# A change to a kernel

A Trainium2 kernel in raw Bass. Each change is traced through the code before it is run; then its result is given, and at the end why.

## The inputs

From the reference program:

~~~python
D_MODEL = 1024
BATCH = 1
SEQ = 256
DEPTH = 2
GRID_W = 64
CTX_LEN = 256
HEAD_DIM = 64
A_HEADS = 4
A_VDIM = 2 * HEAD_DIM
A_WIDTH = A_HEADS * A_VDIM
B_HEADS = 8
B_KV_HEADS = 2
B_REP = B_HEADS // B_KV_HEADS
B_WIDTH = B_HEADS * HEAD_DIM
A_Q_COLS = A_HEADS * 2 * HEAD_DIM
A_K_COLS = A_HEADS * 2 * HEAD_DIM
A_V_COLS = A_WIDTH
B_Q_COLS = B_HEADS * HEAD_DIM
B_K_COLS = B_KV_HEADS * HEAD_DIM
B_V_COLS = B_KV_HEADS * HEAD_DIM
IN_COLS = A_Q_COLS + A_K_COLS + A_V_COLS + B_Q_COLS + B_K_COLS + B_V_COLS
IN_SPLITS = (A_Q_COLS,
             A_Q_COLS + A_K_COLS,
             A_Q_COLS + A_K_COLS + A_V_COLS,
             A_Q_COLS + A_K_COLS + A_V_COLS + B_Q_COLS,
             A_Q_COLS + A_K_COLS + A_V_COLS + B_Q_COLS + B_K_COLS)
MIX_WIDTH = A_WIDTH + B_WIDTH
CONV_WIDTH = 3
MLP_HIDDEN = 4 * D_MODEL
ROPE_THETA = 10000.0
ROPE_FREQS = HEAD_DIM // 4
Q_BLOCK = 128
N_EVEN = (DEPTH + 1) // 2
N_ODD = DEPTH // 2
N_MOD = 6
EPS = 1e-6
DEPTH_2 = 1
def setup_inputs(seed=0):
    out = dict(first_inputs(seed))
    for name, value in second_inputs(seed + 1).items():
        if name != "x":
            out[name + "_2"] = value
    return out
def setup_inputs(seed=0):
    import zlib
    import numpy as np
    out = dict(_drawn_inputs(seed))
    spreads = {}
    factors = {'diff_lambda': 8.0,
     'diff_subln_g': 8.0,
     'q_norm_g': 8.0,
     'k_norm_g': 8.0,
     'conv_b': 8.0,
     'moba_q_gain_2': 5.832,
     'moba_k_gain_2': 4.59,
     'ffn_norm_g_2': 8.0,
     'peer_w_q_2': 3.982,
     'peer_sub_keys_2': 3.956,
     'peer_u_2': 4.364,
     'peer_v_2': 3.966}
    for name, (base, spread) in spreads.items():
        noise = np.random.default_rng([zlib.crc32(name.encode()), seed]).standard_normal(out[name].shape)
        drawn = base * np.exp(spread * noise) if base else spread * noise
        out[name] = __import__('jax').numpy.asarray(drawn.astype(out[name].dtype))
    for name, factor in factors.items():
        out[name] = (out[name] * factor).astype(out[name].dtype)
    return out
~~~

## The kernel

This version passes the check below. Parts that the changes do not touch are left out, as marked.

~~~python
from contextlib import ExitStack, contextmanager
import numpy as np
import concourse.bass as bass
from concourse import mybir
F32 = mybir.dt.float32
F32R = mybir.dt.float32r
U32 = mybir.dt.uint32
ALU = mybir.AluOpType
ACT = mybir.ActivationFunctionType
AX_X = mybir.AxisListType.X
P = 128
T = 256
# ... lines 13 to 16 left out
UNIT = 1024
# ... lines 18 to 24 left out
HID_TILES = 4 * D // P
# ... lines 26 to 31 left out
ADA_UNITS = 48
EARLY_ADA = 8
ASIDE = 2 * ADA_UNITS - 2 * EARLY_ADA
# ... lines 35 to 42 left out
ASIDE_PER_MAP = [2, 1] * 8
ASIDE_FRONT = sum(ASIDE_PER_PROJ)
ASIDE_MLP = 24
PAIRED = 16
ASIDE_FROM = 8
# ... lines 48 to 52 left out
    here, after = PROJ_TILES[n], (PROJ_TILES + [None])[n + 1]
# ... lines 54 to 56 left out
STAGES = [("ada0", EARLY_ADA), ("proj", N_PROJ), ("attn_out", 8), ("mlp0", 64),
          ("conv_in", 24), ("conv_out", 8), ("mlp1", 64), ("in2_qk", 16), ("in2_v", 8), ("in2_gates", 28),
          ("ret_out", 8), ("moba_out", 4), ("out2", 8), ("peer_q", 16), ("peer_keys", 2),
          ("peer_u", N_EXP), ("peer_v", N_EXP)]
FIRST_UNIT = {}
N_UNITS = 0
for _name, _n in STAGES:
    FIRST_UNIT[_name] = N_UNITS
# ... lines 65 to 69 left out
SPLIT_STAGES = ("attn_out", "mlp0", "conv_in", "conv_out", "mlp1",
# ... lines 71 to 93 left out
ASIDE_DONE = sum(ASIDE_PER_MAP) + ASIDE_FRONT
def column_of(k):
    return ASIDE_ORDER[k if k < PAIRED_FROM else k + PAIRED]
# ... lines 97 to 121 left out
class Count:
    def __init__(self):
        self.n, self.i, self.per = 0, None, 0
    def add(self, k=1):
        self.n += k
        return self.now()
    def now(self):
        return self.n if self.i is None else self.i * self.per + self.n
# ... lines 130 to 140 left out
def build(nc, stream, x_t, x_rows, ctx_t, params, consts, decay, lam_in, rel_bias, onehot, dist_mask, scale_w, aside_w, c_rows, ln_rows,
          bias_rows, gate_cols, out):
    with ExitStack() as ctx:
# ... lines 144 to 200 left out
        hid = area(14848, 4, T)
# ... lines 202 to 204 left out
        h_hi_1, h_hi_2, h_hi_3 = h_part("arena", 10752), h_part("arena", 19456), h_part("late")
# ... lines 206 to 213 left out
        h_parts_1, h_parts_2, h_parts_3 = h_parts("arena", 10752), h_parts("arena", 19456), h_parts("late", 0)
# ... lines 215 to 327 left out
        aside_done = sem("aside_done")
# ... lines 329 to 386 left out
        mark = {}
        def at_trip(i, per, value):
            return value if i is None else i * per + value
        def unit_hi(act, u, i=None):
            s = u % RING
            act.wait_ge(landed[s], at_trip(i, 16 * TRIP // RING, 16 * (u // RING + 1)))
            act.activation(ring_hi[:, s, :], ring[:, s, :], ACT.Copy).then_inc(hi_ready, 1)
        def unit_lo(eng, u, i=None):
            s = u % RING
            eng.wait_ge(hi_ready, at_trip(i, TRIP, SPLIT_NO[u]))
            eng.tensor_tensor(ring_lo[:, s, :], ring[:, s, :], ring_hi[:, s, :],
                              ALU.subtract).then_inc(lo_ready[s], 1)
        block = ctx.enter_context(nc.Block())
        @block.tensor
        def _(pe):
            fills = [Count() for _ in range(8)]
            n_squared = Count()
# ... lines 404 to 430 left out
            def h_tile(u, h_hi, bank, i=None):
                w_hi, w_lo = split_unit(u, i)
                start_fill(bank)
                for w, x in ((w_hi, h_hi), (w_hi, h_lo), (w_lo, h_hi)):
                    if w is w_lo:
                        wait_unit_lo(u, i)
                    for kc in range(KC):
                        begin = w is w_hi and x is h_hi and kc == 0
                        m = pe.matmul(ps[:, bank, 0:T], w[:, kc * P:(kc + 1) * P], x[:, kc, :], start=begin,
                                      stop=w is w_lo and kc == KC - 1)
                        if begin:
                            m.then_inc(units_begun, 1)
                m.then_inc(full[bank], 1)
                fills[bank].add()
            def h_pair_tile(u, parts, h_hi, bank, i=None):
                w_hi, w_lo = split_unit(u, i)
                start_fill(bank)
                for kc in range(KC):
                    m = pe.matmul(ps[:, bank, :], w_hi[:, kc * P:(kc + 1) * P], parts[kc], start=kc == 0, stop=False,
                                  skip_group_check=True)
                    if kc == 0:
                        m.then_inc(units_begun, 1)
                wait_unit_lo(u, i)
                for kc in range(KC):
                    m = pe.matmul(ps[:, bank, 0:T], w_lo[:, kc * P:(kc + 1) * P], h_hi[:, kc, :], start=False,
                                  stop=kc == KC - 1, skip_group_check=True)
                m.then_inc(full[bank], 1)
                fills[bank].add()
# ... lines 459 to 462 left out
            n_norm = Count()
# ... lines 464 to 529 left out
            def turn_rows():
                def turn(tt, order):
# ... lines 532 to 541 left out
                    mark["turned", n_norm.n, tt] = [fills[b].n for b in range(8)]
                rows = [fills[b].n for b in range(4)]
                mark["rows", n_norm.n] = rows
# ... lines 545 to 698 left out
            n_attn, n_qk = Count(), Count()
# ... lines 700 to 777 left out
            for m in range(MAPS + 3):
# ... lines 779 to 802 left out
                            pe.wait_ge(emptied[3], values_at[0])
                            pe.wait_ge(emptied[7], values_at[1])
                        values_a(hd - 8)
                if 2 <= m < MAPS + 2:
                    b = 4 + m % 2
                    pe.wait_ge(attn_ready, n_attn.add())
                    start_fill(b)
                    for kt in range(4):
                        t = pe.transpose(ps[:, b, kt * P:(kt + 1) * P], attn[:, m % 2, kt * P:(kt + 1) * P],
                                         const("ident"))
                    t.then_inc(full[b], 1)
                    fills[b].add()
                    mark["map_turned", m - 2] = fills[b].n
                if m == MAPS:
                    head_o_squares(0)
                if m == MAPS + 2:
                    spread_o_roots(0)
            def parts_tile(parts, x_hi, x_lo, col, bank, u, begin):
                w_hi, w_lo = parts
                start_fill(bank)
                n_kc = x_hi.shape[1]
                for w, x in ((w_hi, x_hi), (w_hi, x_lo), (w_lo, x_hi)):
                    if w is w_lo:
                        wait_unit_lo(u)
                    for kc in range(n_kc):
                        first = w is w_hi and x is x_hi and kc == 0
                        m = pe.matmul(ps[:, bank, 0:T], w[:, col(kc):col(kc) + P], x[:, kc, :], start=first,
                                      stop=w is w_lo and kc == n_kc - 1)
                        if first and begin:
                            m.then_inc(units_begun, 1)
                m.then_inc(full[bank], 1)
                fills[bank].add()
            def out_rows(stage, x_hi, x_lo, order, ready_at):
                def ready(kc):
                    return lambda: pe.wait_ge(tile_ready, ready_at(kc))
                for b in range(4):
                    start_fill(b)
                for n in range(KC - GROUP):
                    kc = order[n]
                    rows_unit(FIRST_UNIT[stage] + n, x_hi[:, kc, :], x_lo[:, kc, :], ready(kc), lambda: None, first=n == 0)
                    if stage == "attn_out" and n == 1:
                        head_o_squares(1)
                    if stage == "attn_out" and n == 2:
                        spread_o_roots(1)
                last = order[KC - GROUP:]
                rows_group(FIRST_UNIT[stage] + KC - GROUP, [x_hi[:, kc, :] for kc in last], [x_lo[:, kc, :] for kc in last],
                           [ready(kc) for kc in last], [lambda: None] * GROUP)
            out_rows("attn_out", mix_hi, mix_lo, MIX_ORDER, lambda kc: MIX_TILES_AT[kc])
            n_hid = Count()
            def mlp(l):
                u0 = FIRST_UNIT[f"mlp{l}"]
                def hid_waits():
                    n = n_hid.add()
                    return (lambda: pe.wait_ge(hid_hi_ready, n)), (lambda: pe.wait_ge(hid_lo_ready, n))
# ... lines 857 to 866 stand in the diff
                    h_tile(u0 + j, h_hi_1, 4 + j % 2)
                for b in range(4):
                    start_fill(b)
                for j in range(4):
                    down_up(j)
                with rolled(pe, 6, [(fills[4], 2), (fills[5], 2), (n_hid, 4)]) as i:
                    for j in range(4, 8):
                        down_up(j, i)
                waits = [hid_waits() for _ in range(GROUP)]
                rows_group(u0 + 60, [hid_hi[:, j, :] for j in range(4)], [hid_lo[:, j, :] for j in range(4)],
                           [w[0] for w in waits], [w[1] for w in waits])
            def h_tiles(stage, n_tiles, h_hi, parts=None):
                u = FIRST_UNIT[stage]
                first_tiles(u, h_hi)
                mark["first", stage] = (fills[4].n, fills[5].n)
                for n in range(2, n_tiles):
                    if parts is None:
                        h_tile(u + n, h_hi, 4 + n % 2)
                    else:
                        h_pair_tile(u + n, parts, h_hi, 4 + n % 2)
            turn_rows()
            mlp(0)
            turn_rows()
            h_tiles("conv_in", 8, h_hi_1)
            turn_gates(1)
            with rolled(pe, 2, [(fills[4], 4), (fills[5], 4)]) as i:
                for n in range(8, 16):
                    h_tile(FIRST_UNIT["conv_in"] + n, h_hi_1, 4 + n % 2, i)
            mark["conv_gb"] = (fills[4].n, fills[5].n)
            out_rows("conv_out", conv_hi, conv_lo, range(KC), lambda kc: 6 + kc + 1)
            turn_rows()
            mlp(1)
            turn_rows()
            h_tiles("in2_qk", 16, h_hi_2, h_parts_2)
            u = FIRST_UNIT["in2_v"]
            for v in range(2):
                h_v_units(u, h_hi_2, 2 * v)
                u += 4
            pe.wait_ge(emptied[4], fills[4].now())
            pe.wait_ge(emptied[5], fills[5].now())
            pe.wait_ge(squared, n_squared.add())
            def gate_tile(n, bank=None):
                if 8 <= n < 16:
                    h_pair_tile(gate_at(n), h_parts_2, h_hi_2, 4 + n % 2)
                else:
                    h_tile(gate_at(n), h_hi_2, 4 + n % 2 if bank is None else bank)
            def mean_columns(means, n):
                start_fill(6)
                for q in range(2 * KC):
                    m = pe.matmul(ps[:, 6, n * q:n * (q + 1)], sq[:, q // 2, q % 2 * P:(q % 2 + 1) * P], means, start=True,
                                  stop=True)
                m.then_inc(full[6], 1)
                fills[6].add()
            def spread_columns(f, group, heads):
# ... lines 921 to 939 left out
            mark["gates"] = (fills[4].n, fills[5].n)
# ... lines 941 to 1010 left out
            mark["ret_out"] = (fills[4].n, fills[5].n)
# ... lines 1012 to 1017 left out
            mark["moba_out"] = (fills[4].n, fills[5].n)
# ... lines 1019 to 1037 left out
            def peer_u_tile(n, i=None):
                h_tile(FIRST_UNIT["peer_u"] + n, h_hi_3, 4 + n % 2, i)
# ... lines 1040 to 1053 left out
            mark["ungated"] = (fills[4].n, fills[5].n)
            def token_gates(g):
# ... lines 1056 to 1063 left out
                mark["group", g] = [fills[b].n for b in range(4)]
# ... lines 1065 to 1073 left out
            mark["experts"] = [fills[b].n + 1 for b in range(4)]
# ... lines 1075 to 1100 left out
        def _(act):
            drains = {4: Count(), 5: Count()}
            steps = Count()
# ... lines 1104 to 1142 left out
            n_var = Count()
# ... lines 1144 to 1157 left out
            def aside_load(k):
                s = k % ASIDE_SLOTS
                if k >= ASIDE_SLOTS:
                    act.wait_ge(aside_done, k - ASIDE_SLOTS + 1)
                act.dma_start(aside[s], aside_w[k if k < PAIRED_FROM else k + PAIRED]).then_inc(aside_in[s], 16)
# ... lines 1163 to 1167 left out
            def paired_sum(k):
# ... lines 1169 to 1172 left out
                if k + ASIDE_SLOTS < PAIRED:
# ... lines 1174 to 1183 left out
            def norm_rows(r):
                for k in range(2):
                    act.dma_start(ln_at[r % 2][:, k, :], on_all(ln_rows, 2 * r + k)).then_inc(ln_rows_in[r], 16)
            act.wait_ge(lam_sum, 1)
            act.activation(lam2, lam2, ACT.Exp).then_inc(act_step, 1)
            for k in range(ASIDE_SLOTS - 1):
                aside_load(k)
            act.wait_ge(row_ready, 1)
            aside_load(ASIDE_SLOTS - 1)
            for n in range(FRONT_PROJ):
# ... lines 1194 to 1204 left out
                for k in aside_after(n):
                    aside_load(k + ASIDE_SLOTS)
            for k in range(ASIDE_SLOTS):
                paired_load(k)
            n_nmax = Count()
# ... lines 1210 to 1247 left out
            for m in range(MAPS + 2):
# ... lines 1249 to 1257 left out
                if m < B_MAPS:
                    for k in aside_at_map(m):
                        if k + ASIDE_SLOTS < ASIDE_DONE:
                            aside_load(k + ASIDE_SLOTS)
                    if m >= 1:
                        paired_sum(m - 1)
                if m == B_MAPS:
                    paired_sum(PAIRED - 1)
# ... lines 1266 to 1268 left out
                if m == B_MAPS + 1:
                    act.wait_ge(paired_done, PAIRED)
                    act.dma_start(resid[:, :, :], x_rows.rearrange("t p d -> p t d")).then_inc(x_rows_in, 16)
                    norm_rows(0)
# ... lines 1273 to 1276 left out
                if m >= MAPS:
                    unit_hi(act, FIRST_UNIT["attn_out"] + m - MAPS)
            unit_hi(act, FIRST_UNIT["attn_out"] + 2)
            o_squares(1)
            unit_hi(act, FIRST_UNIT["attn_out"] + 3)
            roots(4)
            for n in range(4, KC):
                unit_hi(act, FIRST_UNIT["attn_out"] + n)
            n_centred = Count()
            n_norm, n_stat, n_scale, n_square = Count(), Count(), Count(), Count()
# ... lines 1287 to 1313 left out
            def norm_to_h(scale, bias_, h_hi, u_next, rms=False):
# ... lines 1315 to 1317 left out
                        act.wait_ge(x_ready, 4 * (r - 3) + 2 * tt + half + 1)
                        square_sum(tt, half)
                    def keep(tt):
                        for half in range(2):
                            act.activation(resid[:, tt, half * 512:(half + 1) * 512], ps[:, 2 * tt + half, :], ACT.Copy)
                    if r == 3:
                        deviation(0)
                    for half in range(2):
                        square_half(0, half)
                    root_of_sums(0, root_ps[0])
                    keep(0)
                    if r == 3:
                        deviation(1)
                else:
                    if r:
                        act.wait_ge(resid_done, r)
                    deviation(0)
                act.wait_ge(scale_ready, n_scale.add())
                for half in range(2):
                    scaled_row(0, half, not rms)
                def high_parts(tt, ks):
                    full_at = mark["turned", r, tt]
                    for kc in ks:
                        b = TURN_BANKS[kc // 2]
                        if kc % 2 == 0:
                            act.wait_ge(full[b], full_at[b])
                        m = to_features(h_hi[:, kc, tt * P:(tt + 1) * P], turn_ps[kc][:, tt * P:(tt + 1) * P], kc, scale, bias_)
                        if tt == 1:
                            m.then_inc(h_act, 1)
                        elif kc % 2 == 1:
                            m.then_inc(emptied[b], 1)
                if rms:
                    if r > 3:
                        square_half(1, 0)
                    high_parts(0, range(RMS_ACT_TILES))
                    if r == 3:
                        square_half(1, 0)
                    square_half(1, 1)
                    root_of_sums(1, root_ps[1])
                else:
                    high_parts(0, range(2))
                    deviation(1)
                    high_parts(0, (4, 5))
                act.wait_ge(scale_ready, n_scale.add())
                scaled_row(1, 1, not rms)
                if not rms:
                    high_parts(0, (2, 3))
                high_parts(1, range(4, KC))
                act.wait_ge(h_act, 2 + 4 * r + 4)
                if bias_ is not None:
                    for kc in range(4, KC):
                        m = to_features(turn_ps[kc], turn_ps[kc], kc, scale, bias_)
                    m.then_inc(affine, 1)
                if rms:
# ... lines 1372 to 1377 stand in the diff
                    b = 4 + j % 2
                    act.wait_ge(full[b], drains[b].add())
                    act.activation(hid[:, j % 4, :], ps[:, b, 0:T], ACT.Relu).then_inc(emptied[b], 1)
# ... lines 1381 to 1400 stand in the diff
                    act.activation(hid[:, j % 4, :], hid[:, j % 4, :], ACT.Relu).then_inc(relu_done, 1)
                    act.wait_ge(relu_done, n_relu.add())
                    act.activation(hid2[:, j % 4, :], hid[:, j % 4, :], ACT.Square).then_inc(hid_ready, 1)
                for j in range(3):
                    hidden(j)
                    unit_hi(act, u0 + 3 + j)
                hidden(3)
                unit_hi(act, u0 + 6)
                unit_hi(act, u0 + 7)
                for j in range(4, 7):
# ... lines 1411 to 1416 stand in the diff
                        unit_hi(act, u0 + 2 * j + 1, i)
                        summed_hidden(j)
                summed_hidden(31)
                unit_hi(act, u0 + 62)
                unit_hi(act, u0 + 63)
            def first_hi(stage):
                for n in range(2):
                    unit_hi(act, FIRST_UNIT[stage] + n)
            def split_and_drain(stage, n, dst, func=ACT.Copy, i=None, ahead=True):
                if ahead:
                    unit_hi(act, FIRST_UNIT[stage] + n + 2, i)
                drain(4 + n % 2, dst, func)
            norm_to_h(gs, bs, h_hi_1, FIRST_UNIT["mlp0"])
            mlp(0)
            norm_to_h(gs, bs, h_hi_1, FIRST_UNIT["conv_in"])
            act.wait_ge(resid_done, 1)
            norm_rows(2)
            for n in range(24):
                if n == 12:
                    gates_out(1)
                if n == 16:
                    gate_rows(1)
                if n == 20:
                    act.wait_ge(row_out, 16)
                    toeplitz = bass.AP(bias_rows.tensor, bias_rows.offset, [[1, P], [DIST, 8], [1, T]])
                    act.dma_start(bias, toeplitz).then_inc(bias_in, 16)
                if n % 3 != 1:
                    split_and_drain("conv_in", n, conv_z[:, n % 3 * 8 + n // 3, :])
                else:
                    unit_hi(act, FIRST_UNIT["conv_in"] + n + 2)
                    drains[4 + n % 2].add()
            for n in range(2, KC):
                unit_hi(act, FIRST_UNIT["conv_out"] + n)
            act.wait_ge(resid_done, 2)
            norm_rows(3)
            norm_to_h(gs, bs, h_hi_1, FIRST_UNIT["mlp1"])
            mlp(1)
            norm_to_h(param("mix_g", 0, 8), None, h_hi_2, FIRST_UNIT["in2_qk"], rms=True)
            act.dma_start(dec, decay).then_inc(dec_in, 16)
            for n in range(2):
                split_and_drain("in2_qk", n, zz[:, n, :])
            for n in range(2, 16):
                unit_hi(act, FIRST_UNIT["in2_qk"] + n + 2)
                drains[4 + n % 2].add()
            act.wait_ge(emptied[4], drains[4].now())
            act.wait_ge(emptied[5], drains[5].now())
            act.activation(sq, zz[:, 8:16, :], ACT.Square).then_inc(squared, 1)
            for n in range(2, 8):
                unit_hi(act, FIRST_UNIT["in2_v"] + n)
            first_hi("in2_gates")
            def gate_drain(n, func=ACT.Copy, bank=None):
                if n < 22:
                    unit_hi(act, FIRST_UNIT["in2_gates"] + n + 2 if n < 8 else gate_at(n + 2))
# ... lines 1470 to 1476 left out
            for n in range(2, 4):
                unit_hi(act, LATE_V + n)
            for n in range(8, 10):
                unit_hi(act, gate_at(n))
# ... lines 1481 to 1502 left out
            def beside(m):
# ... lines 1504 to 1510 left out
                if m in (15, 16):
                    unit_hi(act, FIRST_UNIT["ret_out"] + m - 15)
            attention(16, exp_m, evac_m, beside)
            for k, c in enumerate((slice(24, 32), slice(32, 40))):
                act.activation(zz[:, c, :], zz[:, c, :], ACT.Sigmoid).then_inc(gate_exp, 1)
                if k == 0:
                    for n in range(2, 4):
                        unit_hi(act, FIRST_UNIT["ret_out"] + n)
            for n in range(4, KC):
                unit_hi(act, FIRST_UNIT["ret_out"] + n)
            for n in range(4):
                unit_hi(act, FIRST_UNIT["moba_out"] + n)
            for b in (4, 5):
                drains[b].add(KC)
            for n in range(KC):
                unit_hi(act, FIRST_UNIT["out2"] + n)
# ... lines 1527 to 1529 left out
            for n in range(2, 16):
                if n < 14:
                    unit_hi(act, FIRST_UNIT["peer_q"] + n + 2)
# ... lines 1533 to 1542 left out
            def expert_hi(e, i=None, row=None):
                if e >= 3:
                    unit_hi(act, FIRST_UNIT["peer_v"] + e, i)
                act.activation(e_hi[:, e % 4, :], act_e[:, e if row is None else row, :], ACT.Copy).then_inc(e_hi_ready, 1)
            for k in range(GATED_UNITS):
# ... lines 1548 to 1550 left out
                unit_hi(act, FIRST_UNIT["peer_u"] + n + 2)
                for g in groups_before(k):
                    low, high = HOT_BANKS[g % 2]
                    act.wait_ge(full[low], mark["group", g][low])
                    act.wait_ge(full[high], mark["group", g][high])
                    if g >= 2:
                        act.wait_ge(emptied[low], mark["group", g - 2][low])
# ... lines 1558 to 1569 left out
            unit_hi(act, FIRST_UNIT["peer_v"] + 2)
# ... lines 1571 to 1581 left out
        def _(dve):
            steps = Count()
            reads = {b: Count() for b in (0, 1, 2, 3, 6, 7)}
# ... lines 1585 to 1593 left out
            n_rstd = Count()
# ... lines 1595 to 1612 left out
            def aside_column(k):
                s = k % ASIDE_SLOTS
                l, at_col = column_of(k)
                dve.wait_ge(aside_in[s], 16 * (k // ASIDE_SLOTS + 1))
                dve.scalar_tensor_tensor(out=aside[s], in0=aside[s], scalar=1.0, in1=c_all, op0=ALU.mult, op1=ALU.mult,
                                         accum_out=mod[l][:, at_col, 0:1]).then_inc(aside_done, 1)
            def add_bias(l, at_col, n, done, paired_too=0):
                dve.wait_ge(aside_done, done)
# ... lines 1621 to 1729 left out
            for n in range(FRONT_PROJ):
# ... lines 1731 to 1752 left out
                for k in aside_after(n):
                    aside_column(k)
            dve.wait_ge(emptied[6], reads[6].n)
            n_exp, n_at = Count(), Count()
# ... lines 1757 to 1810 left out
            n_tile = Count()
# ... lines 1812 to 1833 left out
            for m in range(MAPS + 3):
# ... lines 1835 to 1842 left out
                elif B_MAPS < m <= MAPS:
                    if m == MAPS:
                        dve.wait_ge(full[4 + (m - 3) % 2], mark["map_turned", m - 3])
# ... lines 1846 to 1863 left out
                if m < B_MAPS:
                    for k in aside_at_map(m):
                        aside_column(k)
# ... lines 1867 to 1883 left out
            def wait_branch(name):
                dve.wait_ge(emptied[4], mark[name][0])
                dve.wait_ge(emptied[5], mark[name][1])
# ... lines 1887 to 1894 left out
            n_cent, n_norm, n_dev, n_x = Count(), Count(), Count(), Count()
# ... lines 1896 to 1940 left out
            n_scale, n_stat = Count(), Count()
# ... lines 1942 to 1945 left out
            def high_parts_of_row0(scale, bias_, h_hi, first):
                full_at = mark["turned", n_norm.n, 0]
# ... lines 1948 to 1954 left out
            def to_h(scale, bias_, h_hi):
                r = n_norm.n
                full_at = mark["turned", r, 1]
# ... lines 1958 to 1964 left out
                dve.wait_ge(h_dve, 2 + 4 * r + 4)
                if bias_ is not None:
                    for kc in range(4):
                        step(features(turn_ps[kc], turn_ps[kc], kc, scale, bias_))
                    settle()
                for q, b in enumerate(TURN_BANKS):
                    if q == 2:
                        dve.wait_ge(h_act, 2 + 4 * r + 4)
                        if bias_ is not None:
                            dve.wait_ge(affine, r + 1)
                    if bias_ is not None:
                        dve.tensor_tensor(h_lo[:, 2 * q:2 * q + 2, :], ps[:, b, :].rearrange("p (a b) -> p a b", a=2),
                                          h_hi[:, 2 * q:2 * q + 2, :], ALU.subtract).then_inc(emptied[b], 1)
                    else:
                        for kc in (2 * q, 2 * q + 1):
                            m = dve.scalar_tensor_tensor(out=h_lo[:, kc, :], in0=turn_ps[kc], scalar=scale[:, kc:kc + 1],
                                                         in1=h_hi[:, kc, :], op0=ALU.mult, op1=ALU.subtract)
                        m.then_inc(emptied[b], 1)
                n_norm.add()
            def layer_norm(gate):
                summed_row(0, 0, gate)
                summed_row(0, 1, gate)
                mean_of_row0()
                summed_row(1, 0, gate)
                scale_of_row(0)
                summed_row(1, 1, gate)
                variance_of_row1()
                scale_of_row(1)
                dve.tensor_scalar(halves(xn, 1, 0), ps[:, 2, :], row_scale[:, 1:2], row_shift[:, 1:2], ALU.mult,
                                  ALU.add).then_inc(emptied[2], 1)
                high_parts_of_row0(gs, bs, h_hi_1, ACT_TILES)
                to_h(gs, bs, h_hi_1)
            def scaled_x(tt):
                return dve.tensor_scalar(halves(xn, 1, 0), ps[:, 2, :], row_scale[:, 1:2], None, ALU.mult)
            def rms_norm(x_of, g, h_hi, between=None):
                gain = param(g, 0, 8)
                x_of(0, 0)
                x_of(0, 1)
                if between is not None:
                    between()
                x_of(1, 0)
                if between is None:
                    scale_of_row(0, shifted=False)
                x_of(1, 1)
                high_parts_of_row0(gain, None, h_hi, RMS_ACT_TILES)
                scale_of_row(1, shifted=False)
                scaled_x(1).then_inc(emptied[2], 1)
                to_h(gain, None, h_hi)
            n_hid = Count()
            def sum_of_halves(dst, b, fill, i=None, per=0):
                dve.wait_ge(full[b], at_trip(i, per, fill))
                dve.tensor_reduce(dst, ps[:, b, :].rearrange("p (a t) -> p t a", a=2), AX_X, ALU.add).then_inc(emptied[b], 1)
            def summed_tiles(stage, dst, n_tiles):
# ... lines 2018 to 2027 stand in the diff
                    dve.wait_ge(hid_hi_ready, n_hid.now())
                    dve.tensor_tensor(hid_lo[:, j % 4, :], hid2[:, j % 4, :], hid_hi[:, j % 4, :],
                                      ALU.subtract).then_inc(hid_lo_ready, 1)
# ... lines 2031 to 2048 stand in the diff
                for j in range(4, 7):
# ... lines 2050 to 2055 stand in the diff
                        hidden(j)
                        up_sum(j + 1, i)
                hidden(31)
                unit_lo(dve, u0 + 62)
                unit_lo(dve, u0 + 63)
            unit_lo(dve, FIRST_UNIT["attn_out"] + KC - 1)
            dve.wait_ge(x_rows_in, 16)
            step(add_bias(0, SH2, 2 * KC, ASIDE_DONE, PAIRED))
            settle()
# ... lines 2065 to 2071 stand in the diff
            dve.wait_ge(resid_done, 1)
            layer_norm(g_rows[0][:, 1, :])
            step(dve.memset(conv_u[:, :, 0:1], 0.0))
            step(dve.memset(conv_u[:, :, T + 1:T + 2], 0.0))
            settle()
            def conv_bank(n):
                return 4 + n % 2, mark["conv_gb"][n % 2] - 12 + n // 2 + 1
            step(add_bias(1, G1, KC, ASIDE - PAIRED, PAIRED))
            add_bias(1, G2, KC, ASIDE - PAIRED).then_inc(gate_column, 1)
            for kc in range(KC):
                if kc == 0:
                    unit_lo(dve, FIRST_UNIT["conv_in"] + 2)
                if kc == 3:
                    gates_turned(1)
                b, fill = conv_bank(3 * kc)
                dve.wait_ge(emptied[b], fill)
                b, fill = conv_bank(3 * kc + 1)
                dve.wait_ge(full[b], fill)
                dve.tensor_tensor(conv_u[:, kc, 1:T + 1], ps[:, b, 0:T], conv_z[:, kc, :],
                                  ALU.mult).then_inc(emptied[b], 1)
                dve.wait_ge(emptied[b], fill)
                if kc < KC - 1:
                    unit_lo(dve, FIRST_UNIT["conv_in"] + 3 * kc + 3)
                y_ps = ps[:, 6 + kc % 2, 0:T]
                step(dve.tensor_scalar(y_ps, conv_u[:, kc, 0:T], param("conv_w", kc), param("conv_b", kc),
                                       ALU.mult, ALU.add))
                for tap in (1, 2):
                    settle()
                    step(dve.scalar_tensor_tensor(out=y_ps, in0=conv_u[:, kc, tap:tap + T],
                                                  scalar=param("conv_w", 8 * tap + kc), in1=y_ps,
                                                  op0=ALU.mult, op1=ALU.add))
                settle()
                b, fill = conv_bank(3 * kc + 2)
                dve.wait_ge(emptied[b], fill)
                step(dve.tensor_tensor(y_ps, y_ps, conv_z[:, 16 + kc, :], ALU.mult))
                settle()
                split_tile(y_ps, conv_hi[:, kc, :], conv_lo[:, kc, :])
            unit_lo(dve, FIRST_UNIT["conv_out"] + KC - 1)
            step(add_bias(1, SH2, 2 * KC, ASIDE - PAIRED))
            settle()
            fold(2, 1, SC2, SH2)
# ... lines 2113 to 2119 stand in the diff
                b = 2 * tt + half
                c = slice(half * 512, (half + 1) * 512)
                step(dve.scalar_tensor_tensor(out=ps[:, b, :], in0=ps[:, b, :], scalar=mean_var[:, tt, 0:1],
                                              in1=ln_at[1][:, 0, c], op0=ALU.subtract if tt else ALU.add, op1=ALU.mult))
                settle()
                dve.scalar_tensor_tensor(out=ps[:, b, :], in0=ps[:, b, :], scalar=row_scale[:, tt:tt + 1],
                                         in1=ln_at[1][:, 1, c], op0=ALU.mult, op1=ALU.add).then_inc(x_ready, 1)
                dve.wait_ge(x_ready, n_x.add())
            gate = g_rows[1][:, 1, :]
            summed_row(0, 0, gate)
            summed_row(0, 1, gate)
            mean_of_row0()
            summed_row(1, 0, gate)
            scale_of_row(0, shifted=False, signal=False)
            def second_row():
                summed_row(1, 1, gate)
                scale_of_row(0, shifted=False)
                variance_of_row1()
                scale_of_row(1, shifted=False, signal=False)
            rms_norm(block1_x, "mix_g", h_hi_2, second_row)
            summed_tiles("in2_qk", zz, 16)
            for v in range(2):
                for tt in range(2):
                    b = 2 * v + tt
                    filled(b)
                    dve.tensor_copy(rv[:, tt, 512 * v:512 * (v + 1)], ps[:, b, :]).then_inc(emptied[b], 1)
            flat_z = zz.rearrange("p a b -> p (a b)")
            def column_roots(k, n):
                inverse_root(k, n)
                dve.sem_inc(rstd_ready, 1)
            heads = variance(6, 32)
            rope(7, zz[:, 0:2, :], 2, "cos_1d", "sin_1d")
            column_roots(heads, 32)
            for f in range(1, 4):
                rope(7 - f % 2, zz[:, 2 * f:2 * f + 2, :], 2, "cos_1d", "sin_1d")
            dve.sem_inc(qk_ready, 1)
            for f in range(4):
                dst = flat_z[:, 2048 + 512 * f:2048 + 512 * (f + 1)]
                b = 2 + f % 2
                filled(b)
                dve.scalar_tensor_tensor(out=dst, in0=dst, scalar=mqg if f < 2 else param("mk_g"), in1=ps[:, b, :],
                                         op0=ALU.mult, op1=ALU.mult).then_inc(emptied[b], 1)
            dve.wait_ge(dec_in, 16)
            def ret_copy(hd):
                b = 6 + hd % 2
                filled(b)
                dve.tensor_copy(ret[:, hd, :], ps[:, b, 0:T]).then_inc(emptied[b], 1)
            for hd in range(8):
                b = hd % 4
                filled(b)
                dve.tensor_tensor(sdec[:, hd % 2, :], ps[:, b, 0:DEC], dec[:, hd, :], ALU.mult).then_inc(sdec_ready, 1)
                dve.wait_ge(sdec_ready, hd + 1)
                dve.sem_inc(emptied[b], 1)
                if hd >= 1:
# ... lines 2174 to 2187 left out
            def summed_gate(n):
                sum_of_halves(zz[:, 16 + n, :], 4 + n % 2, mark["gates"][n % 2] + 2 + (n - 8) // 2)
# ... lines 2190 to 2246 left out
            def branch_bank(name, n):
                return 4 + n % 2, mark[name][n % 2] - 4 + n // 2 + 1
# ... lines 2249 to 2254 left out
            for n in range(KC):
                b, fill = branch_bank("moba_out", n)
                dve.wait_ge(full[b], fill)
                if n == 0:
                    for q in (4, 5):
                        dve.wait_ge(emptied[q], mark["ret_out"][q - 4])
# ... lines 2261 to 2272 left out
            unit_lo(dve, FIRST_UNIT["out2"] + KC - 1)
# ... lines 2274 to 2368 left out
            def gate_tokens(g, units):
# ... lines 2370 to 2376 left out
                dve.wait_ge(emptied[low], mark["group", g][low])
                dve.sem_inc(emptied[high], 1)
            n_u = [Count(), Count()]
            n_u[0].n, n_u[1].n = mark["ungated"]
            def gate_unit(k):
# ... lines 2382 to 2386 left out
                dve.wait_ge(emptied[b], mark["group", last_group][b])
# ... lines 2388 to 2395 left out
            def expert_lo(e, i=None, row=None):
# ... lines 2397 to 2399 left out
                if e % 2 == 0:
                    unit_lo(dve, FIRST_UNIT["peer_v"] + e, i)
            for k in range(GATED_UNITS):
                for g in groups_before(k):
                    for b in HOT_BANKS[g % 2]:
                        dve.wait_ge(full[b], mark["group", g][b])
# ... lines 2406 to 2419 left out
            for tt in range(2):
                for half in range(2):
                    b = 2 * tt + half
                    dve.wait_ge(full[b], mark["experts"][b])
# ... lines 2424 to 2426 left out
        def _(pool):
            def units_lo(stage, trips, which=range(TRIP)):
                with pool.Fori(0, trips) as i:
                    for n in which:
                        unit_lo(pool, FIRST_UNIT[stage] + n, i)
# ... lines 2432 to 2437 left out
            for k in range(PAIRED):
# ... lines 2439 to 2441 left out
            n_pool = Count()
            def residual(r):
                after = mark["rows", r]
# ... lines 2445 to 2462 left out
            def first_parts(stage):
                for n in range(2):
# ... lines 2465 to 2467 left out
                    unit_lo(pool, u)
            def mlp_lo(l, r):
                u0 = FIRST_UNIT[f"mlp{l}"]
# ... lines 2471 to 2473 left out
                first_parts(f"mlp{l}")
                for n in (5, 7):
                    unit_lo(pool, u0 + n)
                    piece()
                for n in (9, 11, 13, 15, 17, 19):
                    unit_lo(pool, u0 + n)
                    piece()
                with pool.Fori(0, 5) as i:
                    for n in odd:
                        unit_lo(pool, u0 + 20 + n, i)
                unit_lo(pool, u0 + 61)
            for n in range(KC - 1):
                unit_lo(pool, FIRST_UNIT["attn_out"] + n)
# ... lines 2487 to 2489 left out
            for n in range(3, 24):
                if n % 3:
                    unit_lo(pool, FIRST_UNIT["conv_in"] + n)
                if n % 3 == 2 or n == 4:
                    next(pieces)
            for n in range(KC - 1):
                unit_lo(pool, FIRST_UNIT["conv_out"] + n)
            mlp_lo(1, 2)
            first_parts("in2_qk")
            for n in range(2, 8):
                unit_lo(pool, FIRST_UNIT["in2_qk"] + n)
            with pool.Fori(0, 5) as i:
                for n in range(8, 16):
                    unit_lo(pool, FIRST_UNIT["in2_qk"] + n, i)
            for n in range(20, 24):
                unit_lo(pool, gate_at(n))
            units_lo("ret_out", 1)
            for n in range(4):
                unit_lo(pool, FIRST_UNIT["moba_out"] + n)
            for n in range(KC - 1):
                unit_lo(pool, FIRST_UNIT["out2"] + n)
            first_parts("peer_q")
            for n in range(2, 16):
                unit_lo(pool, FIRST_UNIT["peer_q"] + n)
# ... lines 2514 to 2578 left out
def _units(a):
# ... lines 2580 to 2583 left out
    def mlp(w1, w2):
        up, down = tiles(w1), w2.reshape(HID_TILES, P, UNIT)
        body = np.stack([down[:-GROUP], up[GROUP:]], axis=1).reshape(-1, P, UNIT)
        return [up[:GROUP], body, down[-GROUP:]]
# ... lines 2588 to 2600 left out
    return [
        wide(a["ada_w"][0])[:EARLY_ADA], proj,
        rows(np.concatenate([wo[:512], wo_b]))[list(MIX_ORDER)], *mlp(a["mlp_w1"][0], a["mlp_w2"][0]),
        np.stack([tiles(gate_c), tiles(xv), tiles(gate_b)], axis=1).reshape(-1, P, UNIT), rows(a["conv_w_out"][0]), *mlp(a["mlp_w1"][1], a["mlp_w2"][1]),
# ... lines 2605 to 2658 left out
~~~

## The check

Each version is built for the chip and then run in the instruction-level simulator with its race detector on. The run must end, and the outputs must be finite and agree with the reference within bounds. A version can fail by a data race, a semaphore race, a deadlock, NaN or inf, wrong values, a read of memory that it has not written, or a refusal by the build. The simulator fills memory that was never written with NaN and refuses most reads of bytes that still belong to an earlier tile.

## Change 1, to the kernel above

~~~diff
--- before.py
+++ after.py
@@ -857,10 +857,7 @@
                 def down_up(j, i=None):
                     wait_hi, wait_lo = hid_waits()
                     rows_unit(u0 + 4 + 2 * j, hid_hi[:, j % 4, :], hid_lo[:, j % 4, :], wait_hi, wait_lo, i, first=j == 0)
-                    if l == 0:
-                        h_tile(u0 + 5 + 2 * j, h_hi_1, 4 + j % 2, i)
-                    else:
-                        h_pair_tile(u0 + 5 + 2 * j, h_parts_1, h_hi_1, 4 + j % 2, i)
+                    h_pair_tile(u0 + 5 + 2 * j, h_parts_1, h_hi_1, 4 + j % 2, i)
                 first_tiles(u0, h_hi_1)
                 mark["up", l] = (fills[4].n, fills[5].n)
                 for j in range(2, 4):
@@ -1372,6 +1369,7 @@
                     keep(1)
                 act.wait_ge(hi_ready, SPLIT_NO[u_next + 1])
                 n_norm.add()
+            n_relu = Count()
             def mlp(l):
                 u0 = FIRST_UNIT[f"mlp{l}"]
                 def hidden(j):
@@ -1381,20 +1379,6 @@
                     act.wait_ge(emptied[b], drains[b].now())
                     act.activation(hid2[:, j % 4, :], hid[:, j % 4, :], ACT.Square).then_inc(hid_ready, 1)
                 unit_hi(act, u0 + 2)
-                if l == 0:
-                    for j in range(31):
-                        hidden(j)
-                        for n in ((3 + j,) if j < 3 else (2 * j, 2 * j + 1)):
-                            unit_hi(act, u0 + n)
-                        if 0 <= j - ASIDE_FROM + 2 < ASIDE_MLP:
-                            aside_load(ASIDE_DONE + j - ASIDE_FROM + 2)
-                    hidden(31)
-                    unit_hi(act, u0 + 62)
-                    unit_hi(act, u0 + 63)
-                    act.wait_ge(aside_done, ASIDE - PAIRED)
-                    norm_rows(1)
-                    return
-                n_relu = Count()
                 def summed_hidden(j):
                     b = 4 + j % 2
                     act.wait_ge(emptied[b], drains[b].add())
@@ -1411,6 +1395,19 @@
                     unit_hi(act, u0 + 2 * j)
                     unit_hi(act, u0 + 2 * j + 1)
                     summed_hidden(j)
+                if l == 0:
+                    for j in range(7, 31):
+                        unit_hi(act, u0 + 2 * j)
+                        unit_hi(act, u0 + 2 * j + 1)
+                        summed_hidden(j)
+                        if 0 <= j - ASIDE_FROM + 2 < ASIDE_MLP:
+                            aside_load(ASIDE_DONE + j - ASIDE_FROM + 2)
+                    summed_hidden(31)
+                    unit_hi(act, u0 + 62)
+                    unit_hi(act, u0 + 63)
+                    act.wait_ge(aside_done, ASIDE - PAIRED)
+                    norm_rows(1)
+                    return
                 with rolled(act, 6, [(drains[4], 2), (drains[5], 2), (n_relu, 4)]) as i:
                     for j in range(7, 11):
                         unit_hi(act, u0 + 2 * j, i)
@@ -2018,10 +2015,11 @@
                 first = mark["first", stage]
                 for n in range(2, n_tiles):
                     sum_of_halves(dst[:, n, :], 4 + n % 2, first[n % 2] + n // 2)
-            def split_hidden(u0):
+            def split_hidden(l):
+                u0 = FIRST_UNIT[f"mlp{l}"]
                 def up_sum(j, i=None):
                     b = j % 2
-                    sum_of_halves(hid[:, j % 4, :], 4 + b, mark["up", 1][b] + j // 2, i, 2)
+                    sum_of_halves(hid[:, j % 4, :], 4 + b, mark["up", l][b] + j // 2, i, 2)
                 def hidden(j):
                     dve.wait_ge(hid_ready, n_hid.add())
                     dve.tensor_copy(hid_hi[:, j % 4, :], hid2[:, j % 4, :]).then_inc(hid_hi_ready, 1)
@@ -2031,18 +2029,6 @@
                 for j in range(3):
                     unit_lo(dve, u0 + 2 + j)
                     hidden(j)
-                if u0 == FIRST_UNIT["mlp0"]:
-                    for j in range(3, 31):
-                        hidden(j)
-                        unit_lo(dve, u0 + 2 * j)
-                        if 0 <= j - ASIDE_FROM < ASIDE_MLP:
-                            aside_column(ASIDE_DONE + j - ASIDE_FROM)
-                    hidden(31)
-                    if 31 - ASIDE_FROM < ASIDE_MLP:
-                        aside_column(ASIDE_DONE + 31 - ASIDE_FROM)
-                    unit_lo(dve, u0 + 62)
-                    unit_lo(dve, u0 + 63)
-                    return
                 hidden(3)
                 unit_lo(dve, u0 + 6)
                 up_sum(4)
@@ -2050,6 +2036,18 @@
                     unit_lo(dve, u0 + 2 * j)
                     hidden(j)
                     up_sum(j + 1)
+                if l == 0:
+                    for j in range(7, 31):
+                        unit_lo(dve, u0 + 2 * j)
+                        hidden(j)
+                        up_sum(j + 1)
+                        if 0 <= j - ASIDE_FROM < ASIDE_MLP:
+                            aside_column(ASIDE_DONE + j - ASIDE_FROM)
+                    hidden(31)
+                    aside_column(ASIDE_DONE + 31 - ASIDE_FROM)
+                    unit_lo(dve, u0 + 62)
+                    unit_lo(dve, u0 + 63)
+                    return
                 with rolled(dve, 6, [(n_hid, 4)]) as i:
                     for j in range(7, 11):
                         unit_lo(dve, u0 + 2 * j, i)
@@ -2065,7 +2063,7 @@
             fold(0, 0, SC2, SH2)
             dve.wait_ge(gate_rows_in[0], 16)
             layer_norm(g_rows[0][:, 0, :])
-            split_hidden(FIRST_UNIT["mlp0"])
+            split_hidden(0)
             step(add_bias(1, SH1, 2 * KC, ASIDE - PAIRED))
             settle()
             fold(1, 1, SC1, SH1)
@@ -2113,7 +2111,7 @@
             dve.wait_ge(gate_rows_in[1], 16)
             dve.wait_ge(resid_done, 2)
             layer_norm(g_rows[1][:, 0, :])
-            split_hidden(FIRST_UNIT["mlp1"])
+            split_hidden(1)
             dve.wait_ge(resid_done, 3)
             dve.wait_ge(ln_rows_in[3], 32)
             def block1_x(tt, half):
~~~

### Trace

1. Hunks in order.
 - PE `down_up`: the `l == 0` branch with `h_tile` goes; both layers call `h_pair_tile` with `h_parts_1`, banks 4/5, 512 columns wide.
 - ACT: `n_relu = Count()` moves out of `mlp`; it counts `relu_done`.
 - ACT `mlp`: the old layer 0 loop over `range(31)` goes, with its `hidden`, `unit_hi`, `aside_load`, its wait on `aside_done` and `norm_rows(1)`.
 - ACT `mlp`: a new layer 0 loop, `range(7, 31)`, after the shared j = 4..6 loop, with `summed_hidden` and `aside_load`.
 - DVE `split_hidden(l)`: takes the layer; the fill number comes from `mark["up", l]`.
 - DVE: the old layer 0 loop, `range(3, 31)` with `aside_column`, goes.
 - DVE: a new layer 0 loop, `range(7, 31)`, with `up_sum` and `aside_column`, then a tail.
 - Two call sites pass 0 and 1.

2. PE. `h_pair_tile` multiplies `w_hi` by `parts[kc]` over the whole bank with `start=kc == 0`, then adds `w_lo` times `h_hi` to columns 0:256. Columns 256:512 therefore hold the `w_hi` by low-part product, provided `parts[kc]` pairs high with low; its definition is left out. Does layer 0 fill `h_parts_1`? `layer_norm` calls `to_h(gs, bs, h_hi_1)` before both MLPs, and the printed `h_lo` writes are common to both, so layer 0 prepares the same bytes. A 512-column fp32 output is one 2 KiB bank, which the Trainium skill gives as the limit of one matmul output. `start_fill`, `units_begun`, `full[bank]` and `fills[bank]` each advance as in `h_tile`, so the counts hold.

3. Bank handover. The old drain was ACT `activation(... Relu).then_inc(emptied[b], 1)`. Now tiles j = 0..3 still use `hidden`, and tiles 4..31 are drained by DVE: `tensor_reduce(...).then_inc(emptied[b], 1)` after `full[b]`. It remains one increment per fill. ACT's `summed_hidden(j)` waits `emptied[b]` at `drains[b].add()`, so it reads `hid` after the reduction. For j = 4, `mark["up", 0][0] + 2`: the mark follows tiles 0 and 1, so the mark stands for tile 0 in bank 4, tile 2 is +1 and tile 4 is +2. For j = 31 in bank 5, `mark + 15`; bank 5 holds tiles 1, 3, ..., 31, and tile 31 is 15 after tile 1. The fill numbers agree.

4. `hid` reuse. `up_sum(4)` rewrites `hid` slot 0. Has ACT finished squaring tile 0? DVE ran `hidden(0)`, whose `wait_ge(hid_ready, n_hid.add())` follows that Square's increment. In the loop, `hidden(j)` precedes `up_sum(j + 1)`; tile j - 3, the previous holder of slot (j + 1) % 4, was waited for three tiles back. For `hid2`, the Square of tile j + 4 starts only after `up_sum(j + 4)`, which stands after `hidden(j + 3)` on DVE; `hidden(j)` there includes its subtract, and the printed read of `hid2` by the subtract is three iterations older. Its completion is signalled by `hid_lo_ready`, which PE awaits in the down unit. No new bank or slot conflict shows.

5. `n_relu`. Layer 0 makes 28 increments of `relu_done` (tiles 4..31). A fresh counter in layer 1 would wait for 1 when 28 is already reached; the hoisted counter begins at 28 and waits for 29. That line is needed and present.

6. Weight splits. ACT in layer 0: `u0 + 2`, then 3, 4, 5, then 6, 7, then pairs 8..13 for j = 4..6, pairs 14..61 for j = 7..30, then 62, 63. Every unit appears once, in ring order. DVE: 2, 3, 4, then 6, 8, 10, 12, then 14..60 even, then 62, 63. Pool's odd list is unchanged and common to both layers. Sound.

7. The aside columns, DVE side. The removed loop ran `aside_column(ASIDE_DONE + j - ASIDE_FROM)` for j = 8..30 and then 31: offsets 0..22 and 23. The new loop from j = 7 gives offsets 0 (j = 8) to 22 (j = 30), and the tail gives 23. All 24 are consumed.

8. The aside columns, ACT side. The removed loop ran j = 0..30 under `if 0 <= j - ASIDE_FROM + 2 < ASIDE_MLP`, with `ASIDE_FROM = 8` and `ASIDE_MLP = 24`: offset 0 at j = 6, offset 23 at j = 29. The new loop starts at j = 7: offset 7 - 8 + 2 = 1, and ends with 23 at j = 29. Is offset 0 loaded in the shared j = 4..6 loop? That loop holds only `unit_hi(act, u0 + 2 * j)`, `unit_hi(act, u0 + 2 * j + 1)` and `summed_hidden(j)`. So `aside_load(ASIDE_DONE)` is no longer issued there.

9. Is column ASIDE_DONE loaded elsewhere? The map loop guards with `if k + ASIDE_SLOTS < ASIDE_DONE`, which excludes it. In numbers: `ASIDE` = 96 - 16 = 80, `ASIDE - PAIRED` = 64, and 24 columns in this MLP make `ASIDE_DONE` 40, so columns 0..39 are consumed before it. In the old code column 40 got its one load at j = 6; a second one elsewhere would have duplicated it.

10. The consequence. Let S be `ASIDE_SLOTS`, whose value is left out, and s = 40 % S. Slot s has received loads of s, s + S, ... below 40, which is 40 // S loads, so `aside_in[s]` stands at 16 * (40 // S). DVE at j = 8 calls `aside_column(40)`: `dve.wait_ge(aside_in[s], 16 * (k // ASIDE_SLOTS + 1))`, one load more than exists. The next load into that slot is column 40 + S, and `aside_load` first does `act.wait_ge(aside_done, k - ASIDE_SLOTS + 1)`, that is 41, which only column 40 itself can supply. The circle is closed for any S.

11. Could ACT move past it another way? DVE has executed `up_sum(9)` in its j = 8 iteration before stopping, so ACT can pass `summed_hidden(9)`. At j = 10, `summed_hidden(10)` waits `emptied[4]` for the drain of tile 10, made only by DVE's `up_sum(10)` in iteration j = 9. DVE never reaches it. ACT stops there, or earlier at the `aside_done` wait if S is small. PE then lacks hidden tiles and an emptied bank and stops as well. `act.wait_ge(aside_done, ASIDE - PAIRED)` would be unreachable too.

12. Weighing. The pair product, the halved sum, the relu counter and the splits are consistent on the printed lines. The dropped load of column 40 is certain on every schedule: DVE waits for a DMA that ACT never issues, and ACT waits for DVE. The wait precedes the read of the stale slot, so no wrong value escapes before the stop. The expected result is a hang in the first MLP.

Verdict before the run: it deadlocks (chance of passing: 3 in 100).

### Result

The version deadlocked.

~~~text
DeadlockException: Deadlock detected!
simulate(): machine quiescent with 26 timeline(s) still parked — deadlock:
  core 0 I-11781: parked on SemWait { wait: SyncWait { sync_type: semaphore, id: 148, ant_name: Some("aside_in1"), wait_mode: sem_ge_imm, wait_value: Some(224), wait_reg: None }, receive_overhead_ns: 7 }
  core 0 I-1397: parked on SemWait { wait: SyncWait { sync_type: semaphore, id: 105, ant_name: Some("lo_ready0"), wait_mode: sem_ge_reg, wait_value: None, wait_reg: Some("PE_tmp_1351") }, receive_overhead_ns: 29 }
[cut]
~~~

## Trying a fix

Step 8 names the fault: column `ASIDE_DONE` (40) is never loaded. The `aside_in1` wait for 224 = 16 * 14 fits 40 // 3 + 1 in slot 40 % 3, so `ASIDE_SLOTS` is likely 3. The load belongs before the `range(7, 31)` loop. The message is cut.

~~~diff
--- before.py
+++ after.py
@@ -1397,4 +1397,5 @@
                     summed_hidden(j)
                 if l == 0:
+                    aside_load(ASIDE_DONE)
                     for j in range(7, 31):
                         unit_hi(act, u0 + 2 * j)
~~~

The load goes out after tile 6, before column 41. With three slots it waits for `aside_done` 38, reached before this MLP, and slot 1 then gets its fourteenth load. Iteration j of ACT waits for 32 + j, supplied by DVE in iteration j - 1, so no new circle arises. All 24 columns are loaded once, in order. What remains is the first full run of layer 0's pair product, whose left-out definitions could still hide a race. Chance of passing: 90 in 100.

The patched version passed the check.

The run confirms that loading column 40 frees both queues; the patched version was not run on a chip. It cures the fault and gives up nothing of the change. "Iteration j of ACT waits for 32 + j, supplied by DVE in iteration j - 1" holds only for j = 9 to 29; the 39 and 40 of j = 7 and 8 are met earlier. The load is unguarded, so it fits only `ASIDE_FROM = 8`. Three slots were inferred past a left-out line.

## Why change 1 failed

The rule comes from the code: a wait needs as many increments as it counts, so every `aside_column(k)` needs its own `aside_load(k)`, issued without waiting on that column. Before the change one loop, `range(31)`, ran the guarded call at every trip, j = 6 included. The `lo_ready0` wait is likely a follow-on of the stopped vector queue. A chip would hang too, as the Trainium skill's hang page says of unsatisfiable waits.

The trace in hindsight. The forecast was right, by the real cause. Steps 8 to 10 decided it: offset 0 at j = 6, the new start at offset 1, and the wait that counts one load more than exists. Step 10's words "The circle is closed for any S" are false: the last load in this MLP is column 63, so a load of 40 + S exists only for S up to 23. The run fits S = 3, and ACT then stops at column 43, the earlier of step 11's two places. Step 11 also names the wrong want for the tensor queue: the message shows a wait on `lo_ready0`, a weight's low part, not on hidden tiles or an emptied bank. `ASIDE_DONE` = 40 in step 9 was inferred past the left-out `ASIDE_PER_PROJ`; the printed slot and count fit it. Step 2 rested on the left-out definition of `parts`, step 6 on the left-out `odd`; the patched version uses both and passed, which settles those doubts as far as the check reaches.

To carry over. When a loop is split and its head merged into a shared loop, evaluate every guarded side call at the trips that moved, and match each load index against the consumer's wait count.
